# A change to a kernel

A Trainium2 kernel in raw Bass for eight cores. Each change is traced through the code before it is run; then its result is given, and at the end why.

## The inputs

From the reference program:

~~~python
D_MODEL = 2048
BATCH = 4
SEQ = 2048
DEPTH = 1
DA_HEADS = 8
DA_HEAD_DIM = 64
D_ATTN = DA_HEADS * 2 * DA_HEAD_DIM
ROPE_THETA = 500000.0
ROT_DIM = DA_HEAD_DIM // 4
Q_BLOCK = 128
D_CONV = 1024
CONV_WIDTH = 31
NORM_EPS = 1e-6
SUBLN_EPS = 1e-5
LN_EPS = 1e-5
SPLITS = (D_ATTN, D_ATTN, D_ATTN, D_ATTN, 2 * D_CONV, D_CONV, D_MODEL, D_MODEL)
D_IN = D_ATTN * 4 + 2 * D_CONV + D_CONV + 2 * D_MODEL
kernel_name = 'hybrid_diffattn_conformer_gated_merge'
def setup_inputs(seed: int = 0) -> dict:
    key = jax.random.key(seed)
    ks = jax.random.split(key, 20)
    f32 = jnp.float32
    L = DEPTH
    def nrm(k, shape, scale):
        return jax.random.normal(k, shape, f32) * scale
    return {
        'x': jax.random.normal(ks[0], (BATCH, SEQ, D_MODEL), f32),
        'norm_pre_w': 1.0 + nrm(ks[1], (L, D_MODEL), 0.01),
        'w_in': nrm(ks[2], (L, D_MODEL, D_IN), D_MODEL ** -0.5),
        'lambda_q1': nrm(ks[3], (L, DA_HEAD_DIM), 0.1),
        'lambda_k1': nrm(ks[4], (L, DA_HEAD_DIM), 0.1),
        'lambda_q2': nrm(ks[5], (L, DA_HEAD_DIM), 0.1),
        'lambda_k2': nrm(ks[6], (L, DA_HEAD_DIM), 0.1),
        'subln_w': 1.0 + nrm(ks[7], (L, 2 * DA_HEAD_DIM), 0.01),
        'w_o_attn': nrm(ks[8], (L, D_ATTN, D_MODEL), D_ATTN ** -0.5),
        'b_glu': nrm(ks[9], (L, 2 * D_CONV), 0.01),
        'w_dw': nrm(ks[10], (L, CONV_WIDTH, D_CONV), CONV_WIDTH ** -0.5),
        'b_dw': nrm(ks[11], (L, D_CONV), 0.01),
        'ln_g': 1.0 + nrm(ks[12], (L, D_CONV), 0.01),
        'ln_b': nrm(ks[13], (L, D_CONV), 0.01),
        'w_pw2': nrm(ks[14], (L, D_CONV, D_MODEL), D_CONV ** -0.5),
        'b_pw2': nrm(ks[15], (L, D_MODEL), 0.01),
        'w_out': nrm(ks[16], (L, D_MODEL, D_MODEL), D_MODEL ** -0.5),
        'norm_post_w': 1.0 + nrm(ks[17], (L, D_MODEL), 0.01),
    }
~~~

## The kernel

This version passes the check below. Parts that the changes do not touch are left out, as marked.

~~~python
import collections
import math
from contextlib import ExitStack
import numpy as np
import ml_dtypes
import concourse.bass as bass
import concourse.mybir as mybir
from concourse.bass_utils import run_bass_kernel_spmd
F32 = mybir.dt.float32
BF16 = mybir.dt.bfloat16
I32 = mybir.dt.int32
AF = mybir.ActivationFunctionType
ALU = mybir.AluOpType
AX = mybir.AxisListType
D = 2048
S = 2048
NB = 4
DIN = 11264
C_Q, C_K, C_V, C_ZA, C_GLU, C_ZC, C_GA, C_GC = 0, 1024, 2048, 3072, 4096, 6144, 7168, 9216
LAM_INIT = 0.8 - 0.6 * math.exp(-0.3 * 0)
ROPE_THETA = 500000.0
CF_BGLU, CF_BDW, CF_LNG, CF_LNB, CF_BPW2, CF_WPRE, CF_SUBLN, CF_N = 0, 16, 24, 32, 40, 56, 72, 200
CW_N = 512
CB_ID, CB_TRI, CB_P32, CB_N = 0, 128, 256, 288
FAMILY = {"glu_v": ("gluT", "gluA", "gluU"), "root_v": ("rs", "dg", "dgx"), "sumsq_v": ("s1", "s2"),
# ... lines 26 to 31 left out
COUNTED_ON = {piece: name for name, pieces in FAMILY.items() for piece in pieces}
class Book:
    def __init__(self, nc, es, sems, known=None):
        self.nc, self.es, self.sems, self.known = nc, es, sems, known
        self.now, self.at = {}, {}
    def sem(self, name):
        if name not in self.sems:
            self.sems[name] = self.es.enter_context(self.nc.semaphore(name))
        return self.sems[name]
    def step(self, name, key, by):
        assert (name,) + key not in self.at, (name, key)
        on = COUNTED_ON.get(name, name)
        self.now[on] = self.now.get(on, 0) + by
        self.at[(name,) + key] = self.now[on]
        return self.sem(on), by
    def done(self, name, *key):
        return self.step(name, key, 1)
    def landed(self, name, *key):
        return self.step(name, key, 16)
    def made(self, name, *key):
        return COUNTED_ON.get(name, name), self.known[(name,) + key] if self.known is not None else 0
class Lane:
    def __init__(self, eng, book):
        self.eng, self.book, self.passed = eng, book, {}
    def wait_ge(self, name, value):
        if value > self.passed.get(name, 0):
            self.passed[name] = value
            self.eng.wait_ge(self.book.sem(name), value)
def panel_cols():
    def rng(c, n=256):
        return list(range(c, c + n))
    def dims(c, j):
        return [c + 64 * hc + 8 * jj + d for jj in (2 * j, 2 * j + 1) for hc in range(16) for d in range(8)]
    p = [rng(C_GLU + 128 * c, 128) + rng(C_GLU + 1024 + 128 * c, 128) for c in range(8)]
    p += [rng(C_ZA + 256 * g) for g in range(4)]
    p += [dims(C_Q, j) for j in range(4)] + [dims(C_K, j) for j in range(4)]
    p += [rng(C_V), rng(C_V + 256), rng(C_ZC), rng(C_V + 512), rng(C_ZC + 256), rng(C_V + 768), rng(C_ZC + 512), rng(C_ZC + 768)]
    for k in range(8):
        p += [rng(C_GA + 256 * k), rng(C_GC + 256 * k)]
    return p
P_GLU, P_ZA, P_Q0, P_Q, P_K0, P_K, P_F = 0, 8, 12, 13, 16, 17, 28
P_V = (20, 21, 23, 25)
P_ZC = (22, 24, 26, 27)
LAST = {0: 2, 1: 2, 2: 3}
ND = 144
class Half:
    def __init__(self, half):
        self.half = half
        if half == 0:
            self.first, self.no, self.halo, self.nx = 0, 1152, 0, 0
            self.xg = ((0, 384), (384, 384), (768, 384))
            self.xtg = ()
            self.fg = ((0, 384), (384, 384), (768, 384))
            self.slots = ((0, 2), (2, 2), (4, 2), (6, 2), (8, 1))
            self.fill = ((('v', 1), ('z', 0, 1)), (('v', 2), ('z', 2)), (('z', 3), ('v', 3), ('z', 4)), (('z', 5, 6, 7),))
        else:
            self.first, self.no, self.halo, self.nx = 1152, 896, 32, 1152
            self.xg = ((0, 288), (288, 320), (608, 320))
            self.xtg = tuple((160 * k, 160) for k in range(7))
            self.fg = ((0, 448), (448, 448))
            self.slots = ((0, 1), (1, 2), (3, 2), (5, 2))
            self.fill = ((('v', 1), ('z', 0)), (('z', 1), ('v', 2)), (('z', 2, 3), ('v', 3)), (('z', 4, 5, 6, 7),))
        self.nh = self.no + self.halo
        self.nu = self.no + 32
        self.nt = self.no // 128
        self.nk = (self.no + self.nx) // 128
        self.kg = [(self.halo + c, n, self.first + c, True) for c, n in self.fg]
        if self.nx:
            self.kg += [(c, 384, c, False) for c in (0, 384, 768)]
    def steps(self):
        out = []
        for si, (q0, nq) in enumerate(self.slots):
            t0 = self.first // 128 + q0
            lst = []
            if nq == 2:
                lst.append([(t0, 0, 256, 0, True), (t0 + 1, 128, 128, 256, True)])
                lst += [[(k, 0, 256, 0, False), (k + 1, 0, 256, 256, False)] for k in range(0, t0, 2)]
            else:
                r = t0 % 4
                ent = [(t0 - r + i, 0, 128, 128 * i, False) for i in range(r)] + [(t0, 0, 128, 128 * r, True)]
                lst.append(ent)
                lst += [[(k + i, 0, 128, 128 * i, False) for i in range(4)] for k in range(0, t0 - r, 4)]
            for n, ent in enumerate(lst):
                out.append((si, q0, nq, ent, n == 0, n == len(lst) - 1))
        return out
class Bump:
    def __init__(self, base, at=0):
        self.base, self.at = base, at
    def bf(self, n):
        v = self.base[:, self.at // 2:self.at // 2 + n]
        self.at += 2 * n
        return v
    def f32(self, n):
        v = self.base[:, self.at // 2:self.at // 2 + 2 * n].bitcast(F32)
        self.at += 4 * n
        return v
    def skip(self, n):
        self.at += n
        return self
def memory(nc, H, ps, mem):
    NO, NH, NU, NX, HALO, NT, NK = H.no, H.nh, H.nu, H.nx, H.halo, H.nt, H.nk
    XM, FM = max(n for _, n in H.xg), max(n for _, n in H.fg)
    NG = len(H.fg)
    KG = H.kg
    half = H.half
    NA = 6
    def sb(name, cols, dt):
        return mem.enter_context(nc.sbuf_tensor("%s%d" % (name, half), [128, cols], dt))[:, :]
    hTo_a = sb("hTo", 16 * NH, BF16)
    hTx_a = sb("hTx", 16 * NX, BF16) if NX else None
    wring = sb("wring", 16384, BF16)
    zoz_a = sb("zoz", NT * 1024, BF16)
    uT_a = sb("uT", 8 * NU, BF16)
    R1 = sb("R1", NH, F32)
    cfs = sb("cfs", CF_N + 2 + 17, F32)
    cbs = sb("cbs", CB_N, BF16)
    small = sb("small", 600, F32)
    nt = small[:, 56:128]
    r1 = sb("r1", 48640 if half == 0 else 38336, BF16)
    hTo = hTo_a.rearrange("p (a n) -> p a n", a=16)
    hTx = hTx_a.rearrange("p (a n) -> p a n", a=16) if NX else None
    uT = uT_a.rearrange("p (c n) -> p c n", c=8)
    zoz = zoz_a.rearrange("p (i n) -> p i n", i=NT)
    ident = cbs[:, CB_ID:CB_ID + 128]
    tri = cbs[:, CB_TRI:CB_TRI + 128]
# ... lines 157 to 176 left out
    ssqh = small[:, 324:396].rearrange("p (h i) -> p h i", h=8)
    rstdh = small[:, 396:468].rearrange("p (h i) -> p h i", h=8)
    onesf = small[:, 468:596]
    ssqp, rstdp = small[:, 324:396], small[:, 396:468]
    ssq4 = small[:, 596:600]
    m = Bump(r1)
    So = m.f32(NH)
    Sx = m.f32(NX) if NX else None
    So_end = m.at
    u4 = m.bf(4 * NU).rearrange("p (j n) -> p j n", j=4)
    wdg = [m.bf(1024).rearrange("p (k n) -> p k n", k=32) for k in range(2)]
    ysq = m.f32(FM)
    md = Bump(r1)
    dgx = [md.f32(128) for k in range(9)] if NX else []
    mq = Bump(r1, So_end)
    xsq = [mq.f32(4 * XM) for k in range(2)]
    m.at = max(m.at, mq.at)
    z_at = m.at
    ta = [m.f32(XM) for k in range(2)]
    tg_b = [m.f32(XM) for k in range(2)]
    mz = Bump(r1, z_at)
    zat = [mz.f32(512) for k in range(2)]
    assert mz.at <= m.at
    dg = [m.f32(128) for k in range(3)]
    rx_at = m.at
    xso = [m.f32(4 * 160).rearrange("p (a n) -> p a n", a=4) for k in range(4)] if NX else []
    Rx = Bump(r1, rx_at).f32(NX) if NX else None
    xs_at = m.at
    s1 = m.f32(NO)
    s2 = m.f32(NO)
    yT = m.f32(8 * NO).rearrange("p (c n) -> p c n", c=8)
    mx = Bump(r1, xs_at)
    xs = [mx.f32(4 * XM) for k in range(7)]
    assert mx.at <= m.at
    cw = m.f32(CW_N)
    w4v = cw[:, 0:256].rearrange("p (c k) -> p c k", c=8)
    lamv = cw[:, 256:512]
    m = Bump(r1, So_end)
    csb = m.f32(2 * FM)
    crs = m.f32(2 * FM)
    rp = [m.f32(2 * FM) for k in range(2)]
    kst = [m.bf(FM) for k in range(4)]
    m = Bump(r1)
    KT = [m.bf(128 * NK) for k in range(2)]
    QT = [m.bf(NO) for k in range(2)]
    VA = [m.bf(NK * 260).rearrange("p (m h e) -> p m h e", m=NK, h=2) for k in range(2)]
    ET = [m.bf(1024).rearrange("p (c n) -> p c n", c=2) for k in range(3)]
# ... lines 224 to 234 left out
    mo = Bump(zoz_a)
    sga, sgc, f1, f2 = (mo.f32(FM) for k in range(4))
    if NX:
        m2 = Bump(hTx_a)
        ozT = m2.bf(8 * NO).rearrange("p (h n) -> p h n", h=8)
        wopb = [m2.bf(4096).rearrange("p (w a n) -> p w a n", w=2, a=8) for k in range(2)]
    else:
        ozT = m.bf(8 * NO).rearrange("p (h n) -> p h n", h=8)
        wopb = [b.bf(4096).rearrange("p (w a n) -> p w a n", w=2, a=8) for b in (m, mo)]
    mi = Bump(zoz_a)
    xs.append(mi.f32(4 * XM))
    xs = [v.rearrange("p (a n) -> p a n", a=4) for v in xs]
    xsq = [v.rearrange("p (a n) -> p a n", a=4) for v in xsq]
    me = Bump(hTo_a)
    xr = [me.f32(D) for k in range(2)]
    ost = [me.f32(D), me.f32(D) if half == 0 else m.f32(D)]
    mu = Bump(uT_a)
    junkG = mu.bf(D)
    wvs = mu.f32(D)
    v = dict(locals())
    names = [k for k in v if k not in ('nc', 'H', 'mem', 'sb', 'm', 'md', 'mq', 'mz', 'mx', 'mo', 'mi', 'me', 'mu', 'm2')]
    return collections.namedtuple('Mem', names)(*[v[k] for k in names])
class Plan:
    def __init__(self, H):
        self.units = []
        self.loaded, self.panel_end = set(), {}
        self.empties = {}
        self.v_event = {}
        self.pairs = [(h,) + st for h in range(8) for st in H.steps()]
        self.takes = self.ropes = self.outs = self.scales = self.vs = 0
        self.subs = {}
        self.order(H)
    def add(self, *unit):
        self.units.append(unit)
    def panel(self, k):
        for n in range(LAST.get(k, k + 3) + 1):
            if n < P_F and n not in self.loaded:
                self.loaded.add(n)
                self.add('w', n, None, self.panel_end.get(n - 4))
    def take(self, ids, event):
        b = ids[self.takes % len(ids)]
        self.takes += 1
        freed = self.empties.get(b)
        self.empties[b] = event
        return b, freed
    def order(self, H):
        add = self.add
        NX, NT, NK, NG, KG = H.nx, H.nt, H.nk, len(H.fg), H.kg
        def own_run(i):
            add('cast', i)
            add('sq', i)
            if i % 4:
                add('sum', i - 1)
            if i % 4 == 3:
                add('sum', i)
        gnum = {}
        def glu(cc, g):
            self.panel(P_GLU + cc)
            gnum[cc, g] = len(gnum)
            add('glu', cc, g, gnum[cc, g])
            if g == 2:
                self.panel_end[cc] = ('gluP', gnum[cc, g], 0)
        def glu_ev(cc, g):
            add('glu_ev', cc, g, gnum[cc, g])
        for i in range(4):
            add('xl', i, None)
        self.loaded.update((0, 1, 2))
        add('w', 0, ('xs1', 1), None)
        add('xl', 4, ('W01', 0))
        for i in range(5, 8):
            add('xl', i, None)
        add('w', 1, ('xs5', 5), None)
        add('w', 2, None, None)
        for i in range(4):
# ... lines 309 to 355 left out
        def oth_run():
            if nx[0] > 0:
                add('xsum', nx[0] - 1)
                if nx[0] + 3 < NP:
                    add('xtl', nx[0] + 3, None)
            if nx[0] < NP:
                add('xcast', nx[0])
            nx[0] += 1
        glu_ev(2, 2)
        nc_ = [0]
        def next_conv():
            c = nc_[0]
            nc_[0] += 1
            add('conv', c)
            if c + 1 < 8:
                add('shift', c + 1)
                add('wd', c + 1)
# ... lines 373 to 401 left out
        def next_epi():
            if epi[0] < 8:
                add('ln', epi[0])
                epi[0] += 1
        def cs_scale(g):
            add('crs', g, self.scales)
            self.scales += 1
        def rope(pk, isq, g):
            self.panel(pk)
            r, o = self.ropes, self.outs
            self.ropes += 1
            self.outs += 2
            t = self.takes
            got = [self.take(all8, ('rp', r, ci)) for ci in range(2)]
            add('rope', pk, isq, g, r, o, t, got)
            self.panel_end[pk] = ('kqP', t + 1)
        def plain(pk, isq, jp, ci, g):
            self.panel(pk)
            o, t = self.outs, self.takes
            self.outs += 1
            b, freed = self.take(all8, ('ko', o))
            add('plain', pk, isq, 2 * jp + ci, ci, g, o, t, b, freed)
            self.panel_end[pk] = ('kqP', t)
# ... lines 425 to 466 left out
            def piece(c, tiles=tiles, box=box):
                if c == 0:
                    box['v'] = self.vs
                    self.vs += 1
                    event = ('vA' if H.half == 0 or self.vs % 2 else 'vD', box['v'])
                    box['b'] = self.take(ids, event)
                    for kt in tiles:
                        self.v_event[g, kt] = event
                    self.panel(P_V[g])
                self.add('v', g, box['v'], tiles, c, box['b'][0], box['b'][1])
                if c == 2 * len(tiles) - 1:
                    self.panel_end[P_V[g]] = ('vP', box['v'])
            out += [lambda c=c, piece=piece: piece(c) for c in range(2 * len(tiles))]
        return out
    def attention(self, H):
        add, pairs = self.add, self.pairs
        NS, NG, NT, NA = len(H.slots), len(H.fg), H.nt, 6
# ... lines 484 to 487 left out
        def spent(e, us):
            now[e] = (max(now['dve'], now['pe']) if e == 'dve' else now['pe']) + us
        def run_first(q):
            _, _, cost, unit = q.pop(0)
            spent('dve', cost)
            add(*unit)
            if unit[0] == 'osc' and unit[2] == NT - 1:
                scaled.add(unit[1])
        def pump():
            while now['dve'] <= now['pe'] + 1.0:
                for q in (urgent, lazy):
                    if q and q[0][1] <= now['pe']:
                        run_first(q)
                        break
                else:
                    return
        def run_zlate(flush=False):
            while zlate:
                unit = zlate.pop(0)
                add(*unit)
                if unit[0] == 'prod':
                    spent('dve', 0.6)
                if not flush:
                    return
        def run_masks():
            while masks:
                add('mask', *masks.pop(0))
                spent('dve', 0.3)
        def qk(n):
            ent = pairs[n][4]
            pb = 2 * (n % 2)
            add('qk', n, (self.empties.get(pb), self.empties.get(pb + 1)))
            self.empties[pb] = self.empties[pb + 1] = ('exp', n)
            spent('pe', sum(x[2] for x in ent) / 1280.0)
            for k, (kt, qo, qn, o, masked) in enumerate(ent):
                if masked:
                    masks.append((n, k, o))
        def pv(n):
            h, si, q0, nq, ent, first, final = pairs[n]
            add('pv', n, [self.empties.get(4 + x) for x in range(nq)] if first else ())
            spent('pe', 0.16 * sum(x[2] // 128 for x in ent))
            if final:
                finalize(n, h, si, q0, nq)
# ... lines 531 to 570 left out
        def turns(h, ids):
            def turn(i0, i1):
                assert h in scaled
                b, freed = self.take(ids, ('tuA' if h % 2 else 'tuD', h, i0))
                add('turn', h, i0, i1, b, freed)
            return [lambda i0=i0: turn(i0, min(i0 + 5, NT)) for i0 in range(0, NT, 5)]
        def zc(cc, g):
            box = {}
            def piece(c):
                if c == 0:
                    box['b'] = self.take(fb, ('zt', cc, g))
                    self.panel(P_ZC[cc // 2])
                add('zc', cc, g, c, box['b'][0], box['b'][1])
                if c == 3:
                    self.panel_end[P_ZC[cc // 2]] = ('zcP', cc, g)
                    run_zlate(True)
                    add('zev', cc, g, box['b'][0])
                    spent('dve', 0.6)
                    zlate.extend((('tanh', cc, g), ('prod', cc, g)))
# ... lines 590 to 635 left out
    def merge_panel(self, n):
        self.add('w', P_F + n, None, self.panel_end[P_F + n - 4])
    def merge(self, H):
        add, NG = self.add, len(H.fg)
# ... lines 640 to 668 left out
        add, NT = self.add, H.nt
# ... lines 670 to 688 left out
def units(n0, n1):
    return [list(range(k, min(k + 2, n1))) for k in range(n0, n1, 2)]
def bank_of(ps):
    def bank(b, n=512, off=0):
        return ps[:, 512 * b + off:512 * b + off + n]
    return bank
def panel_view(M, k):
    slot = k % 4
    return M.wring[:, 4096 * slot:4096 * (slot + 1)].rearrange("p (a n) -> p a n", a=16)
def token_tile(H, M, kt):
    if kt < H.nx // 128:
        return M.hTx[:, :, 128 * kt:128 * kt + 128]
    c = H.halo + 128 * kt - H.nx
    return M.hTo[:, :, c:c + 128]
def group_view(H, M, g):
    c, n, t0, own = H.kg[g]
    if own:
        return M.hTo[:, :, c:c + n], M.R1[:, c:c + n]
    return M.hTx[:, :, c:c + n], M.Rx[:, c:c + n]
def tiles_of(H, g):
    c, n = H.xg[g]
    return [c, c + 128, c + n - 128]
def tensor(eng, H, M, book, plan, ps):
    w, done, made = Lane(eng, book), book.done, book.made
    bank = bank_of(ps)
    NX, NT, NG = H.nx, H.nt, len(H.fg)
    pairs = plan.pairs
    def weights(k, dc):
        w.wait_ge(*made('W%d%d' % (k % 4, dc // 4), k))
    def own_tokens():
        w.wait_ge(*made('castv', 10))
        w.wait_ge(*made('casta', 11))
    def foreign_tokens():
        w.wait_ge(*made('xcastv', 4 * len(H.xtg) - 2))
        w.wait_ge(*made('xcasta', 4 * len(H.xtg) - 1))
        w.wait_ge(*made('halo', 0))
    def projection(pk, ci, g, b, freed, *event):
        wv, (tok, _) = panel_view(M, pk), group_view(H, M, g)
        n = H.kg[g][1]
        (own_tokens if H.kg[g][3] else foreign_tokens)()
        if freed:
            w.wait_ge(*made(*freed))
        for dc in range(16):
            weights(pk, dc)
            mm = eng.matmul(bank(b, n), lhsT=wv[:, dc, 128 * ci:128 * ci + 128], rhs=tok[:, dc, :], start=(dc == 0), stop=(dc == 15))
        mm.then_inc(*done(*event))
    for what, *a in plan.units:
# ... lines 736 to 936 left out
        elif what == 'gmm':
            i, k = a
            IT = 16 * NG
# ... lines 940 to 955 left out
            mm.then_inc(*done('gP', i, k))
def scalar(eng, H, M, book, plan, ps, io):
    w, done, made = Lane(eng, book), book.done, book.made
    bank = bank_of(ps)
    NX, NT, NG, half = H.nx, H.nt, len(H.fg), H.half
    pairs = plan.pairs
    eng.dma_start(out=M.cfs[:, 0:CF_N], in_=io["cf"]).then_inc(*book.landed('cf'))
    eng.dma_start(out=M.cbs, in_=io["cb"]).then_inc(*book.landed('cb'))
    for what, *a in plan.units:
        if what == 'cast':
            i, = a
            g, q = divmod(i, 4)
            c, n = H.xg[g]
            if q % 2:
                w.wait_ge(*made('cf'))
                w.wait_ge(*made('xs%d' % (i % 8), i))
                for k in range(4):
                    cast = eng.activation(out=M.hTo[:, 4 * q + k, c:c + n], in_=M.xs[i % 8][:, k, 0:n], func=AF.Copy,
                                          scale=M.wpre[:, 4 * q + k:4 * q + k + 1])
                cast.then_inc(*done('casta', i))
        elif what == 'sq':
            i, = a
            n = H.xg[i // 4][1]
            w.wait_ge(*made('xs%d' % (i % 8), i))
            if i >= 2:
                w.wait_ge(*made('sum', i - 2, 2 if (i - 2) % 4 else 1))
            eng.activation(out=M.xsq[i % 2][:, :, 0:n], in_=M.xs[i % 8][:, :, 0:n], func=AF.Square).then_inc(*done('sq', i))
        elif what == 'xcast':
            i, = a
            k, q = divmod(i, 4)
            c, n = H.xtg[k]
            xv = M.xso[i % 4]
            w.wait_ge(*made('xso%d' % (i % 4), i))
            if q % 2:
                for k in range(4):
                    cast = eng.activation(out=M.hTx[:, 4 * q + k, c:c + n], in_=xv[:, k, :], func=AF.Copy, scale=M.wpre[:, 4 * q + k:4 * q + k + 1])
                cast.then_inc(*done('xcasta', i))
            w.wait_ge(*made('xcasta' if q % 2 else 'xcastv', i))
            eng.activation(out=xv, in_=xv, func=AF.Square).then_inc(*done('xsq', i))
        elif what == 'fac':
            g, = a
            c0, n = H.xg[g]
            w.wait_ge(*made('fac', g))
            eng.activation(out=M.R1[:, c0:c0 + n], in_=bank(7, n), func=AF.Copy).then_inc(*done('R1', g))
        elif what == 'oth_spread':
            for g in range(3):
                w.wait_ge(*made('spread', g))
                eng.activation(out=M.Rx[:, 384 * g:384 * g + 384], in_=bank(7 - g, 384), func=AF.Copy).then_inc(*done('Rx', g))
        elif what == 'glu_ev':
            cc, g, n = a
# ... lines 1006 to 1023 left out
        elif what == 'za':
            n, g, tiles = a
            w.wait_ge(*made('rs', 'own', 12))
            w.wait_ge(*made('gluU', 23))
            if n >= 2:
# ... lines 1029 to 1033 left out
        elif what == 'stats':
            def banks(b):
                return ps[:, 512 * b:512 * (b + NG)].rearrange("p (g n) -> p g n", g=NG)[:, :, 0:M.FM]
            w.wait_ge(*made('stat', 0, NG - 1))
            eng.activation(out=M.s1.rearrange("p (g n) -> p g n", g=NG), in_=banks(2), func=AF.Copy).then_inc(*done('mu'))
            w.wait_ge(*made('v1'))
            eng.activation(out=M.s2, in_=M.s2, func=AF.Sqrt, bias=M.eps5).then_inc(*done('v2'))
        elif what == 'ln':
            cc, = a
            w.wait_ge(*made('ln', cc, 1))
            eng.activation(out=M.uT[:, cc, 32:H.nu], in_=M.yT[:, cc, :], func=AF.Silu, scale=M.lng[:, cc:cc + 1],
                           bias=M.lnb[:, cc:cc + 1]).then_inc(*done('u2', cc))
        elif what == 'att_begin':
            w.wait_ge(*made('lam', 1, 1))
            eng.activation(out=M.lamt[:, 2:4], in_=M.lamt[:, 0:2], func=AF.Exp).then_inc(*done('lamE'))
            for o in range(plan.outs - 4, plan.outs):
                w.wait_ge(*made('kst%d' % (o % 4), o))
        elif what == 'v':
            g, v, tiles, c, b, freed = a
            if c == 2 * len(tiles) - 1 and (half == 0 or v % 2 == 0):
# ... lines 1054 to 1056 left out
                if g >= 2:
                    w.wait_ge(*made('pv', max(n for n, pr in enumerate(pairs) if pr[0] == 2 * g - 3)))
                for x, kt in enumerate(tiles):
                    ev = eng.activation(out=M.VA[g % 2][:, kt, :, 0:128], in_=bank(b, 256, 256 * x).rearrange("p (h e) -> p h e", h=2),
# ... lines 1061 to 1118 left out
def vector(eng, H, M, book, plan, ps):
    w, done, made = Lane(eng, book), book.done, book.made
    bank = bank_of(ps)
    NX, NT, NG, half, NU = H.nx, H.nt, len(H.fg), H.half, H.nu
    pairs = plan.pairs
    NP = 4 * len(H.xtg)
    def summed(xv, q, sv, name, i):
        eng.tensor_tensor(out=xv[:, 0:2, :], in0=xv[:, 0:2, :], in1=xv[:, 2:4, :], op=ALU.add).then_inc(*done(name, i, 0))
        w.wait_ge(*made(name, i, 0))
        if q == 0:
            eng.tensor_tensor(out=sv, in0=xv[:, 0, :], in1=xv[:, 1, :], op=ALU.add).then_inc(*done(name, i, 1))
        else:
            eng.tensor_tensor(out=sv, in0=sv, in1=xv[:, 0, :], op=ALU.add).then_inc(*done(name, i, 1))
            w.wait_ge(*made(name, i, 1))
            eng.tensor_tensor(out=sv, in0=sv, in1=xv[:, 1, :], op=ALU.add).then_inc(*done(name, i, 2))
# ... lines 1134 to 1159 left out
    for what, *a in plan.units:
        if what == 'cast':
            i, = a
            g, q = divmod(i, 4)
            c, n = H.xg[g]
            if q % 2 == 0:
                w.wait_ge(*made('cf'))
                w.wait_ge(*made('xs%d' % (i % 8), i))
                eng.tensor_tensor(out=M.hTo[:, 4 * q:4 * q + 4, c:c + n], in0=M.xs[i % 8][:, :, 0:n],
                                  in1=M.wpre[:, 4 * q:4 * q + 4].unsqueeze(2).to_broadcast([128, 4, n]), op=ALU.mult).then_inc(*done('castv', i))
        elif what == 'sum':
            i, = a
            g, q = divmod(i, 4)
            c, n = H.xg[g]
            w.wait_ge(*made('sq', i))
            summed(M.xsq[i % 2][:, :, 0:n], q, M.So[:, c:c + n], 'sum', i)
        elif what == 'xcast':
# ... lines 1177 to 1183 left out
        elif what == 'xsum':
            i, = a
            k, q = divmod(i, 4)
            c, n = H.xtg[k]
            w.wait_ge(*made('xsq', i))
            summed(M.xso[i % 4], q, M.Sx[:, c:c + n], 'xsum', i)
        elif what == 'halo0':
# ... lines 1191 to 1258 left out
                    eng.tensor_tensor(out=M.s2[:, hc], in0=M.s2[:, hc], in1=M.ysq[:, 0:n], op=ALU.add).then_inc(*done('s2', m))
# ... lines 1260 to 1272 left out
            def grouped(v):
                return v.rearrange("p (g n) -> p g n", g=NG)
# ... lines 1275 to 1471 left out
def gpsimd(eng, H, M, book, plan, io):
    w, done, made, landed = Lane(eng, book), book.done, book.made, book.landed
    for what, *a in plan.units:
        if what == 'w':
            k, gate, ended = a
            slot = k % 4
            if gate:
                w.wait_ge(*made(*gate))
            if ended:
                w.wait_ge(*made(*ended))
            for c in range(4):
                eng.dma_start(out=M.wring[:, 4096 * slot + 1024 * c:4096 * slot + 1024 * (c + 1)],
                              in_=io["wp"][k, :, 1024 * c:1024 * (c + 1)]).then_inc(*landed('W%d%d' % (slot, c), k))
        elif what == 'wop':
            pi, ended = a
            w.wait_ge(*made(*ended))
            if not H.nx:
                w.wait_ge(*made('u2', 7))
                w.wait_ge(*made('neglam'))
            eng.dma_start(out=M.wopb[pi % 2].rearrange("p w a n -> p (w a n)"), in_=io["wop"][pi]).then_inc(*landed('wop%d' % (pi % 2), pi))
        elif what == 'zev':
            cc, g, b = a
            c0, n = H.fg[g]
            w.wait_ge(*made('u2', cc))
            w.wait_ge(*made('zt', cc, g))
            eng.tensor_tensor(out=M.zw[g % 2][:, 0:n], in0=M.uT[:, cc, 32 + c0:32 + c0 + n], in1=M.zt[g % 2][:, 0:n], op=ALU.mult).then_inc(*done('zw', cc, g))
        elif what == 'woutA':
            q, = a
            w.wait_ge(*made('mT', 0))
            eng.dma_start(out=M.woutA[:, 4 * q:4 * q + 4, :].rearrange("p a n -> p (a n)"), in_=io["wout"][q]).then_inc(*landed('woutA%d' % q))
        elif what == 'woutB':
            q, ended = a
            w.wait_ge(*made(*ended))
            eng.dma_start(out=M.wring[:, 4096 * q:4096 * (q + 1)], in_=io["wout"][4 + q]).then_inc(*landed('woutB%d' % q))
def sync(eng, H, M, book, plan, io):
    w, made, landed = Lane(eng, book), book.made, book.landed
    NX, NT, NG, NU = H.nx, H.nt, len(H.fg), H.nu
    ksw = io["ks"].rearrange("h (c j d) n -> j (h c) d n", c=2, j=8, d=8)
    qsw = io["qs"].rearrange("h (c j d) n -> j (h c) d n", c=2, j=8, d=8)
    def piece(base, c, n, q):
        at = (base + c) * D + 512 * n * q
        return io["xf"][at:at + 512 * n].rearrange("(p a n) -> p a n", p=128, a=4)
    def scratch(isq, j, g, o):
        c, n, t0, own = H.kg[g]
        at = t0 - H.first if isq else t0
        w.wait_ge(*made('ko', o))
        eng.dma_start(out=(qsw if isq else ksw)[j][:, :, at:at + n], in_=M.kst[o % 4][:, 0:n]).then_inc(*landed('kst%d' % (o % 4), o))
    for what, *a in plan.units:
        if what == 'xl':
            i, gate = a
            g, q = divmod(i, 4)
            c, n = H.xg[g]
            if gate:
                w.wait_ge(*made(*gate))
            if i >= 8:
                w.wait_ge(*made('casta' if i % 2 else 'castv', i - 8))
                w.wait_ge(*made('sq', i - 8))
            eng.dma_start(out=M.xs[i % 8][:, :, 0:n], in_=piece(0, c, n, q)).then_inc(*landed('xs%d' % (i % 8), i))
        elif what == 'xtl':
            i, gate = a
            k, q = divmod(i, 4)
            c, n = H.xtg[k]
            if gate:
                w.wait_ge(*made(*gate))
            if i >= 4:
                w.wait_ge(*made('xsum', i - 4, 2 if q else 1))
            eng.dma_start(out=M.xso[i % 4], in_=piece(H.nh, c, n, q)).then_inc(*landed('xso%d' % (i % 4), i))
        elif what == 'cw':
            eng.dma_start(out=M.cw, in_=io["cw"]).then_inc(*landed('cw'))
        elif what == 'glu_ev':
            cc, g, n = a
            if g == 2:
                if H.halo == 0:
                    w.wait_ge(*made('init', 4))
                w.wait_ge(*made('gluU', n))
                eng.dma_start(out=io["usc"][cc, :, 0:NU], in_=M.uT[:, cc, :]).then_inc(*landed('usc%d' % cc))
        elif what == 'shift':
            cc, = a
# ... lines 1550 to 1553 left out
            for i in range(4):
                eng.dma_start(out=M.u4[32 * i:32 * i + 32, :, 0:NU - 3], in_=v[:, :, i:i + NU - 3]).then_inc(*landed('u4', cc, i))
        elif what == 'csl':
            g, c = a
            n = H.kg[g][1]
            w.wait_ge(*made('cv', 8 * NG - 1))
            if c:
                w.wait_ge(*made('crs', c - 1))
            eng.dma_start(out=M.csb[:, 0:2 * n], in_=io["cst"][g, :, 0:2 * n]).then_inc(*landed('csb', c))
        elif what == 'rope':
            pk, isq, g, r, o, t, got = a
            scratch(isq, 0, g, o)
            scratch(isq, 1, g, o + 1)
        elif what == 'plain':
            pk, isq, j, ci, g, o, t, b, freed = a
            scratch(isq, j, g, o)
        elif what == 'load_head':
            h, = a
            if h >= 2:
                w.wait_ge(*made('qk', max(n for n, pr in enumerate(plan.pairs) if pr[0] == h - 2)))
            else:
                for o in range(plan.outs - 4, plan.outs):
                    w.wait_ge(*made('kst%d' % (o % 4), o))
            eng.dma_start(out=M.KT[h % 2], in_=io["ks"][h, :, 0:128 * H.nk]).then_inc(*landed('KT%d' % (h % 2), h))
            eng.dma_start(out=M.QT[h % 2], in_=io["qs"][h, :, 0:H.no]).then_inc(*landed('QT%d' % (h % 2), h))
        elif what == 'wvec':
            w.wait_ge(*made('mP', 16 * NG - 1))
            eng.dma_start(out=M.wvs, in_=io["wvec"]).then_inc(*landed('wvec'))
        elif what == 'gload':
            i, = a
            w.wait_ge(*made('mH', 16 * NG - 1, 1))
            if i >= 2:
                w.wait_ge(*made('g2', i - 2, 1))
            eng.dma_start(out=M.xr[i % 2], in_=io["xr"][128 * i:128 * i + 128, :]).then_inc(*landed('xr%d' % (i % 2), i))
        elif what == 'gout':
            i, = a
            for hh in range(2):
                w.wait_ge(*made('g2', i, hh))
                eng.dma_start(out=io["out"][i * 128:(i + 1) * 128, 1024 * hh:1024 * hh + 1024],
                              in_=M.ost[i % 2][:, 1024 * hh:1024 * hh + 1024]).then_inc(*landed('out%d%d' % (i % 2, hh), i))
        elif what == 'gend':
            i = NT - 1
# ... lines 1596 to 1603 left out
def build_once(counts):
    nc = bass.Bass("TRN2", target_bir_lowering=False)
    def dram(name, shape, dt, kind="ExternalInput"):
        return nc.dram_tensor(name, shape, dt, kind=kind).ap()
    half_d = dram("half", [1, 1], I32)
    io = {"xf": dram("xf", [S * D], F32),
          "xr": dram("xr", [1152, D], F32),
          "wp": dram("wp", [44, 128, 4096], F32),
          "wop": dram("wop", [8, 128, 4096], F32),
          "wout": dram("wout", [8, 128, 4096], F32),
          "cf": dram("cf", [128, CF_N], F32),
# ... lines 1615 to 1618 left out
          "out": dram("out", [1152, D], F32, kind="ExternalOutput"),
          "usc": dram("usc", [8, 128, 1184], BF16, kind="Internal"),
          "ks": dram("ks", [8, 128, S], BF16, kind="Internal"),
          "qs": dram("qs", [8, 128, 1152], BF16, kind="Internal")}
    with ExitStack() as es:
        ps = es.enter_context(nc.psum_tensor("ps", [128, 4096], F32))[:, :]
        sems, sides = {}, []
        for half in range(2):
            with ExitStack() as mem:
                H = Half(half)
                sides.append((H, memory(nc, H, ps, mem), Book(nc, es, sems, counts[half] if counts else None), Plan(H)))
        def both(eng, program):
            half = eng.value_load(half_d[0:1, 0:1])
            with eng.If(half < 1):
                program(sides[0])
            with eng.Else():
                program(sides[1])
        with nc.Block() as block:
            @block.tensor
            def _(eng):
                both(eng, lambda s: tensor(eng, s[0], s[1], s[2], s[3], ps))
            @block.scalar
            def _(eng):
                both(eng, lambda s: scalar(eng, s[0], s[1], s[2], s[3], ps, io))
            @block.vector
            def _(eng):
                both(eng, lambda s: vector(eng, s[0], s[1], s[2], s[3], ps))
            @block.gpsimd
            def _(eng):
                both(eng, lambda s: gpsimd(eng, s[0], s[1], s[2], s[3], io))
            @block.sync
            def _(eng):
                both(eng, lambda s: sync(eng, s[0], s[1], s[2], s[3], io))
    return nc, [s[2].at for s in sides]
def build():
    counts = build_once(None)[1]
    return build_once(counts)[0]
def host_consts(inputs, H):
    cf = np.zeros((128, CF_N), np.float32)
    inv = (ROPE_THETA ** (-np.arange(0, 16, 2, dtype=np.float64) / 16)).astype(np.float32)
    cst = np.zeros((5, 128, 896), np.float32)
    for g, (c, n, t0, own) in enumerate(H.kg):
# ... lines 1661 to 1663 left out
        cst[g, :, 0:2 * n] = np.tile(cs.transpose(2, 0, 1), (16, 1, 1)).reshape(128, 2 * n)
# ... lines 1665 to 1671 left out
    cw = np.zeros((128, CW_N), np.float32)
# ... lines 1673 to 1677 left out
    cb = np.zeros((128, CB_N), np.float32)
    cb[:, CB_ID:CB_ID + 128] = np.eye(128)
    cb[:, CB_TRI:CB_TRI + 128] = np.arange(128)[:, None] <= np.arange(128)[None, :]
    cb[:, CB_P32:CB_P32 + 32] = np.tile(np.eye(32), (4, 1))
    return cf, cw, cb.astype(ml_dtypes.bfloat16), cst
def feature_major(x, groups):
    out = []
    for c, n in groups:
        v = x[c:c + n].reshape(n, 4, 4, 128).transpose(1, 3, 2, 0)
        out.append(np.ascontiguousarray(v).reshape(-1))
    return np.concatenate(out)
def make_in_maps(inputs):
# ... lines 1690 to 1703 left out
    for core in range(8):
        b = core // 2
        H = Half(core % 2)
        lo = H.first - H.halo
        xf = np.zeros(S * D, np.float32)
        own = feature_major(x[b, lo:lo + H.nh], H.xg)
        xf[0:own.size] = own
        if H.nx:
            oth = feature_major(x[b], H.xtg)
            xf[own.size:own.size + oth.size] = oth
        xr = np.zeros((1152, D), np.float32)
        xr[0:H.no] = x[b, H.first:H.first + H.no]
        cf, cw, cb, cst = host_consts(npin, H)
# ... lines 1717 to 1719 left out
def kernel(**inputs):
    nc = build()
    maps = make_in_maps(inputs)
    res = run_bass_kernel_spmd(nc, maps, core_ids=list(range(8)))
    out = np.empty((NB, S, D), np.float32)
    for core in range(8):
        H = Half(core % 2)
        out[core // 2, H.first:H.first + H.no] = np.asarray(res.results[core]["out"], np.float32)[0:H.no]
    return out
~~~

## The check

Each version is built for the chip and then run in the instruction-level simulator with its race detector on. The run must end, and the outputs must be finite and agree with the reference within bounds. A version can fail by a data race, a semaphore race, a deadlock, NaN or inf, wrong values, a read of memory that it has not written, or a refusal by the build. The simulator fills memory that was never written with NaN and refuses most reads of bytes that still belong to an earlier tile.

## Change 1, to the kernel above

~~~diff
--- before.py
+++ after.py
@@ -74,6 +74,7 @@
 P_ZC = (22, 24, 26, 27)
 LAST = {0: 2, 1: 2, 2: 3}
 ND = 144
+X0_N, X0_W = 6, 768
 class Half:
     def __init__(self, half):
         self.half = half
@@ -95,9 +96,18 @@
         self.nu = self.no + 32
         self.nt = self.no // 128
         self.nk = (self.no + self.nx) // 128
+        self.x0 = {}
+        for q in range(4):
+            a, b = 4 * self.xg[0][1] * q, 4 * self.xg[0][1] * (q + 1)
+            if b <= X0_N * X0_W:
+                self.x0[q] = list(range(a // X0_W, -(-b // X0_W)))
         self.kg = [(self.halo + c, n, self.first + c, True) for c, n in self.fg]
         if self.nx:
             self.kg += [(c, 384, c, False) for c in (0, 384, 768)]
+    def came(self, i):
+        if i in self.x0:
+            return [('x0%d' % d, 0) for d in self.x0[i]]
+        return [('xs%d' % (i % 8), i)]
     def steps(self):
         out = []
         for si, (q0, nq) in enumerate(self.slots):
@@ -128,7 +138,7 @@
     def skip(self, n):
         self.at += n
         return self
-def memory(nc, H, ps, mem):
+def memory(nc, H, ps, mem, cfs, cbs):
     NO, NH, NU, NX, HALO, NT, NK = H.no, H.nh, H.nu, H.nx, H.halo, H.nt, H.nk
     XM, FM = max(n for _, n in H.xg), max(n for _, n in H.fg)
     NG = len(H.fg)
@@ -137,17 +147,15 @@
     NA = 6
     def sb(name, cols, dt):
         return mem.enter_context(nc.sbuf_tensor("%s%d" % (name, half), [128, cols], dt))[:, :]
+    r1 = sb("r1", 48640 if half == 0 else 38336, BF16)
     hTo_a = sb("hTo", 16 * NH, BF16)
     hTx_a = sb("hTx", 16 * NX, BF16) if NX else None
     wring = sb("wring", 16384, BF16)
     zoz_a = sb("zoz", NT * 1024, BF16)
     uT_a = sb("uT", 8 * NU, BF16)
     R1 = sb("R1", NH, F32)
-    cfs = sb("cfs", CF_N + 2 + 17, F32)
-    cbs = sb("cbs", CB_N, BF16)
     small = sb("small", 600, F32)
     nt = small[:, 56:128]
-    r1 = sb("r1", 48640 if half == 0 else 38336, BF16)
     hTo = hTo_a.rearrange("p (a n) -> p a n", a=16)
     hTx = hTx_a.rearrange("p (a n) -> p a n", a=16) if NX else None
     uT = uT_a.rearrange("p (c n) -> p c n", c=8)
@@ -180,13 +188,24 @@
     ssqp, rstdp = small[:, 324:396], small[:, 396:468]
     ssq4 = small[:, 596:600]
     m = Bump(r1)
+    s1 = m.f32(NO)
+    s2 = m.f32(NO)
+    yT = m.f32(8 * NO).rearrange("p (c n) -> p c n", c=8)
+    x0 = Bump(r1).f32(16 * H.xg[0][1])
+    mx = Bump(r1)
+    xs = [mx.f32(4 * XM) for k in range(7)]
+    assert mx.at <= m.at
+    cw = m.f32(CW_N)
+    w4v = cw[:, 0:256].rearrange("p (c k) -> p c k", c=8)
+    lamv = cw[:, 256:512]
+    So_at = m.at
     So = m.f32(NH)
     Sx = m.f32(NX) if NX else None
     So_end = m.at
     u4 = m.bf(4 * NU).rearrange("p (j n) -> p j n", j=4)
     wdg = [m.bf(1024).rearrange("p (k n) -> p k n", k=32) for k in range(2)]
     ysq = m.f32(FM)
-    md = Bump(r1)
+    md = Bump(r1, So_at)
     dgx = [md.f32(128) for k in range(9)] if NX else []
     mq = Bump(r1, So_end)
     xsq = [mq.f32(4 * XM) for k in range(2)]
@@ -201,16 +220,7 @@
     rx_at = m.at
     xso = [m.f32(4 * 160).rearrange("p (a n) -> p a n", a=4) for k in range(4)] if NX else []
     Rx = Bump(r1, rx_at).f32(NX) if NX else None
-    xs_at = m.at
-    s1 = m.f32(NO)
-    s2 = m.f32(NO)
-    yT = m.f32(8 * NO).rearrange("p (c n) -> p c n", c=8)
-    mx = Bump(r1, xs_at)
-    xs = [mx.f32(4 * XM) for k in range(7)]
-    assert mx.at <= m.at
-    cw = m.f32(CW_N)
-    w4v = cw[:, 0:256].rearrange("p (c k) -> p c k", c=8)
-    lamv = cw[:, 256:512]
+    assert m.at <= (97280 if half == 0 else 76672)
     m = Bump(r1, So_end)
     csb = m.f32(2 * FM)
     crs = m.f32(2 * FM)
@@ -243,7 +253,11 @@
         wopb = [b.bf(4096).rearrange("p (w a n) -> p w a n", w=2, a=8) for b in (m, mo)]
     mi = Bump(zoz_a)
     xs.append(mi.f32(4 * XM))
-    xs = [v.rearrange("p (a n) -> p a n", a=4) for v in xs]
+    def piece(i):
+        n = H.xg[i // 4][1]
+        v = x0[:, 4 * n * i:4 * n * (i + 1)] if i < 4 else xs[i % 8][:, 0:4 * n]
+        return v.rearrange("p (a n) -> p a n", a=4)
+    xp = [piece(i) for i in range(12)]
     xsq = [v.rearrange("p (a n) -> p a n", a=4) for v in xsq]
     me = Bump(hTo_a)
     xr = [me.f32(D) for k in range(2)]
@@ -252,7 +266,7 @@
     junkG = mu.bf(D)
     wvs = mu.f32(D)
     v = dict(locals())
-    names = [k for k in v if k not in ('nc', 'H', 'mem', 'sb', 'm', 'md', 'mq', 'mz', 'mx', 'mo', 'mi', 'me', 'mu', 'm2')]
+    names = [k for k in v if k not in ('nc', 'H', 'mem', 'sb', 'm', 'md', 'mq', 'mz', 'mx', 'mo', 'mi', 'me', 'mu', 'm2', 'piece')]
     return collections.namedtuple('Mem', names)(*[v[k] for k in names])
 class Plan:
     def __init__(self, H):
@@ -297,9 +311,10 @@
         def glu_ev(cc, g):
             add('glu_ev', cc, g, gnum[cc, g])
         for i in range(4):
-            add('xl', i, None)
+            if i not in H.x0:
+                add('xl', i, None)
         self.loaded.update((0, 1, 2))
-        add('w', 0, ('xs1', 1), None)
+        add('w', 0, ('x02', 0), None)
         add('xl', 4, ('W01', 0))
         for i in range(5, 8):
             add('xl', i, None)
@@ -959,8 +974,6 @@
     bank = bank_of(ps)
     NX, NT, NG, half = H.nx, H.nt, len(H.fg), H.half
     pairs = plan.pairs
-    eng.dma_start(out=M.cfs[:, 0:CF_N], in_=io["cf"]).then_inc(*book.landed('cf'))
-    eng.dma_start(out=M.cbs, in_=io["cb"]).then_inc(*book.landed('cb'))
     for what, *a in plan.units:
         if what == 'cast':
             i, = a
@@ -968,18 +981,20 @@
             c, n = H.xg[g]
             if q % 2:
                 w.wait_ge(*made('cf'))
-                w.wait_ge(*made('xs%d' % (i % 8), i))
+                for load in H.came(i):
+                    w.wait_ge(*made(*load))
                 for k in range(4):
-                    cast = eng.activation(out=M.hTo[:, 4 * q + k, c:c + n], in_=M.xs[i % 8][:, k, 0:n], func=AF.Copy,
+                    cast = eng.activation(out=M.hTo[:, 4 * q + k, c:c + n], in_=M.xp[i][:, k, :], func=AF.Copy,
                                           scale=M.wpre[:, 4 * q + k:4 * q + k + 1])
                 cast.then_inc(*done('casta', i))
         elif what == 'sq':
             i, = a
             n = H.xg[i // 4][1]
-            w.wait_ge(*made('xs%d' % (i % 8), i))
+            for load in H.came(i):
+                w.wait_ge(*made(*load))
             if i >= 2:
                 w.wait_ge(*made('sum', i - 2, 2 if (i - 2) % 4 else 1))
-            eng.activation(out=M.xsq[i % 2][:, :, 0:n], in_=M.xs[i % 8][:, :, 0:n], func=AF.Square).then_inc(*done('sq', i))
+            eng.activation(out=M.xsq[i % 2][:, :, 0:n], in_=M.xp[i], func=AF.Square).then_inc(*done('sq', i))
         elif what == 'xcast':
             i, = a
             k, q = divmod(i, 4)
@@ -1164,8 +1179,9 @@
             c, n = H.xg[g]
             if q % 2 == 0:
                 w.wait_ge(*made('cf'))
-                w.wait_ge(*made('xs%d' % (i % 8), i))
-                eng.tensor_tensor(out=M.hTo[:, 4 * q:4 * q + 4, c:c + n], in0=M.xs[i % 8][:, :, 0:n],
+                for load in H.came(i):
+                    w.wait_ge(*made(*load))
+                eng.tensor_tensor(out=M.hTo[:, 4 * q:4 * q + 4, c:c + n], in0=M.xp[i],
                                   in1=M.wpre[:, 4 * q:4 * q + 4].unsqueeze(2).to_broadcast([128, 4, n]), op=ALU.mult).then_inc(*done('castv', i))
         elif what == 'sum':
             i, = a
@@ -1503,6 +1519,18 @@
             q, ended = a
             w.wait_ge(*made(*ended))
             eng.dma_start(out=M.wring[:, 4096 * q:4096 * (q + 1)], in_=io["wout"][4 + q]).then_inc(*landed('woutB%d' % q))
+def first_x(eng, x0, sides, io):
+    for d in range(X0_N):
+        load = eng.dma_start(out=x0[:, X0_W * d:X0_W * (d + 1)], in_=io["xf"][128 * X0_W * d:128 * X0_W * (d + 1)].rearrange("(p n) -> p n", p=128))
+        for s in sides:
+            sem, by = s[2].landed('x0%d' % d, 0)
+        load.then_inc(sem, by)
+def first_tables(eng, cfs, cbs, sides, io):
+    for out, src, name in ((cfs[:, 0:CF_N], io["cf"], 'cf'), (cbs, io["cb"], 'cb')):
+        load = eng.dma_start(out=out, in_=src)
+        for s in sides:
+            sem, by = s[2].landed(name)
+        load.then_inc(sem, by)
 def sync(eng, H, M, book, plan, io):
     w, made, landed = Lane(eng, book), book.made, book.landed
     NX, NT, NG, NU = H.nx, H.nt, len(H.fg), H.nu
@@ -1524,9 +1552,10 @@
             if gate:
                 w.wait_ge(*made(*gate))
             if i >= 8:
-                w.wait_ge(*made('casta' if i % 2 else 'castv', i - 8))
-                w.wait_ge(*made('sq', i - 8))
-            eng.dma_start(out=M.xs[i % 8][:, :, 0:n], in_=piece(0, c, n, q)).then_inc(*landed('xs%d' % (i % 8), i))
+                for k in (i - 8, min(i - 7, 3)):
+                    w.wait_ge(*made('casta' if k % 2 else 'castv', k))
+                    w.wait_ge(*made('sq', k))
+            eng.dma_start(out=M.xp[i], in_=piece(0, c, n, q)).then_inc(*landed('xs%d' % (i % 8), i))
         elif what == 'xtl':
             i, gate = a
             k, q = divmod(i, 4)
@@ -1569,6 +1598,7 @@
             scratch(isq, j, g, o)
         elif what == 'load_head':
             h, = a
+            w.wait_ge(*made('u2', 7))
             if h >= 2:
                 w.wait_ge(*made('qk', max(n for n, pr in enumerate(plan.pairs) if pr[0] == h - 2)))
             else:
@@ -1622,11 +1652,13 @@
           "qs": dram("qs", [8, 128, 1152], BF16, kind="Internal")}
     with ExitStack() as es:
         ps = es.enter_context(nc.psum_tensor("ps", [128, 4096], F32))[:, :]
+        cfs = es.enter_context(nc.sbuf_tensor("cfs", [128, CF_N + 2 + 17], F32))[:, :]
+        cbs = es.enter_context(nc.sbuf_tensor("cbs", [128, CB_N], BF16))[:, :]
         sems, sides = {}, []
         for half in range(2):
             with ExitStack() as mem:
                 H = Half(half)
-                sides.append((H, memory(nc, H, ps, mem), Book(nc, es, sems, counts[half] if counts else None), Plan(H)))
+                sides.append((H, memory(nc, H, ps, mem, cfs, cbs), Book(nc, es, sems, counts[half] if counts else None), Plan(H)))
         def both(eng, program):
             half = eng.value_load(half_d[0:1, 0:1])
             with eng.If(half < 1):
@@ -1639,6 +1671,7 @@
                 both(eng, lambda s: tensor(eng, s[0], s[1], s[2], s[3], ps))
             @block.scalar
             def _(eng):
+                first_tables(eng, cfs, cbs, sides, io)
                 both(eng, lambda s: scalar(eng, s[0], s[1], s[2], s[3], ps, io))
             @block.vector
             def _(eng):
@@ -1648,6 +1681,7 @@
                 both(eng, lambda s: gpsimd(eng, s[0], s[1], s[2], s[3], io))
             @block.sync
             def _(eng):
+                first_x(eng, sides[1][1].x0, sides, io)
                 both(eng, lambda s: sync(eng, s[0], s[1], s[2], s[3], io))
     return nc, [s[2].at for s in sides]
 def build():
@@ -1707,6 +1741,9 @@
         lo = H.first - H.halo
         xf = np.zeros(S * D, np.float32)
         own = feature_major(x[b, lo:lo + H.nh], H.xg)
+        n0 = 4 * H.xg[0][1]
+        rows = own[0:512 * n0].reshape(4, 128, n0).transpose(1, 0, 2).reshape(128, 4 * n0)[:, 0:X0_N * X0_W]
+        own[0:128 * X0_N * X0_W] = rows.reshape(128, X0_N, X0_W).transpose(1, 0, 2).reshape(-1)
         xf[0:own.size] = own
         if H.nx:
             oth = feature_major(x[b], H.xtg)
~~~

### Trace

1. The diff, hunk by hunk.
- `X0_N, X0_W = 6, 768`: six loads of 768 fp32 columns.
- `Half.x0` and `came(i)`: which of the six loads carry piece i, and which semaphore a reader waits on.
- `memory`: takes `cfs` and `cbs` as arguments, allocates `r1` first, and puts `s1`, `s2`, `yT`, `xs`, `cw` at byte 0 of `r1`, with `So` and the rest behind them. `dgx` moves to `So_at`. New views are `x0` and `xp`.
- `Plan.order`: skips `xl` for pieces in `H.x0`; the gate of `w 0` becomes `('x02', 0)`.
- `scalar`: table loads leave; `cast` and `sq` read `xp[i]` after `came(i)`. `vector`: `cast` likewise.
- `first_x` and `first_tables`: DMAs issued before the branch on `half`.
- `sync`: `xl` for i >= 8 waits on two pieces; `load_head` gains a wait on `u2` 7.
- `build_once`: `cfs` and `cbs` live in `es`. `make_in_maps`: reorders the start of `xf`.

2. Which loads carry which piece? Half 0: n = 384, a piece has 1536 columns and ends at 1536, 3072, 4608, 6144. The test `b <= 4608` keeps 0, 1, 2 with loads [0,1], [2,3], [4,5]; piece 3 keeps its `xl`. Half 1: n = 288, 1152 columns, ends 1152, 2304, 3456, 4608, so all four are kept with [0,1], [1,2], [3,4], [4,5]. Piece 1 is columns 1152 to 2303, and loads 1 and 2 cover 768 to 2303. The lists cover every byte.

3. Does the host put matching data there? n0 = 1536 or 1152. `own[0:512*n0]` becomes (4,128,n0), then 128 rows of 4*n0, cut to 4608 columns and written as 6 blocks of (128,768). That fills 589,824 elements. `first_x` reads `xf[128*768*d : 128*768*(d+1)]` with p outermost, the same order. In half 1, 512*1152 = 589,824 is exactly group 0. In half 0, piece 3 begins at 512*384*3 = 589,824, untouched, and `piece(0, c, n, 3)` starts there. The transposed reshape copies, so the assignment does not overwrite its own source. The data agree.

4. Do the six loads hit the right address in both halves? `first_x` uses `sides[1][1].x0`, a view of half 1's `r1`. `cfs` and `cbs` stand before both, and `r1` is now the first tensor of each `mem`, which closes before the next opens. Half 0's larger `r1` thus starts where half 1's does, if the allocation goes on from the same mark. The printed order supports that, and the two halves already share memory by this closing.

5. Does the semaphore count match? `for s in sides` calls `landed('x0%d' % d, 0)` in both books. The semaphore comes from shared `sems`, each book records 16, and only one `then_inc` is issued. The Trainium skill says only the full 16 means the data landed and asks for one semaphore per DMA in flight; six names give that. `xs0` in half 1 now first counts at piece 8 as 16, and the second build takes its values from `at`. `cf` and `cb` follow the same form. Six more semaphores stand against the 256 on the core, of which some are reserved; the total is not printed in full.

6. Slot reuse by pieces 8 to 11. Half 1 has `XM` = 320: `xs[0]` is floats 0 to 1279, over pieces 0 and 1; `xs[1]` 1280 to 2559 over 1 and 2; `xs[2]` 2560 to 3839 over 2 and 3; `xs[3]` 3840 to 5119 over 3. The loop `for k in (i - 8, min(i - 7, 3))` gives (0,1), (1,2), (2,3), (3,3), each with the cast and `sq`. Exact. Can the wider wait stall? `sq 3` needs `sum 1`, which needs `sq 1`; nothing there needs piece 8. Pieces 4 to 6 begin at byte 20480, above x0's 18432 end, and piece 7 is in `zoz`.

7. Space in `r1`, half 1, in bytes. `s1`, `s2`, `yT`: 3584 + 3584 + 28672 = 35840; seven `xs` of 5120 are also 35840, so the assert holds. `cw` to 37888, `So` 3712 and `Sx` 4608 to 46208, `u4` 7424, `wdg` 4096, `ysq` 1792 to 59520, `ta` and `tg_b` 5120 to 64640, `dg` to 66176, `xso` 10240 to 76416. The limit is 76672. Half 0: `cw` ends at 48128, and the rest ends at 75520 of 97280. Rope's buffers from `So_end` end at 64128 in half 1, below `Rx` at 66176.

8. Attention buffers still start at byte 0, now over `s1`, `s2` and `yT`. Half 1: KT to 8192, QT to 11776, VA to 28416, ET to 34560; `yT` is 7168 to 35840. Can KT or QT land while the `ln` Silu still reads `yT`? `load_head` waits on `made('u2', 7)`, the last Silu, itself behind the vector's `ln` work. Closed.

9. Can VA or ET overwrite `yT` too early? ScalarE writes ET and the `vA` copies behind its own `ln` units, provided those precede `att_begin`; its queue is in order. In half 1 the odd `v` units are `vD`, written by VectorE, which is another engine than the Silu reader. ScalarE finishes `lamE` in `att_begin`, and a `neglam` step exists that depends on it; if VectorE passes that first, every earlier Silu is done. VectorE's own `att_begin` and `v` lines are left out, as is the initial fill of VA, so this is not guessed further.

10. Higher attention buffers now lie over `csb`, `rp`, `kst`, `Rx` rather than `yT`. The DMA reads of `kst` are awaited by ScalarE's `att_begin` and by `load_head`; `csb` and `rp` belong to the rope work before that. Half 0's `wop` waits on `u2` 7 and `neglam`. The writes in the left-out views cannot be checked.

11. Could the new `load_head` wait close a cycle? It already waits for the last four `kst` stores, hence all ropes. `ln` needs conv and stats, none of them fed by KT. Only an `ln` queued behind the first exp would lock; the placement of `next_epi` is left out, and no printed line puts it there.

12. Names: `xp[i]` is [128,4,n], legal where `xs` slices stood. `piece` is excluded from the tuple names, `dgx` follows `So`, and `w 0`'s gate `x02` exists in both books. The `cf` table lands before use because `cf` is still awaited by both casts.

13. Weighing: no printed line gives a certain fault. The riskiest access is VA over `yT`, closed on ScalarE by queue order and, for the head loads, by `w.wait_ge(*made('u2', 7))`; VectorE's share rests on left-out lines. Forecast: the check passes, with a data race as the remaining chance.

Verdict before the run: it passes the check (chance of passing: 72 in 100).

### Result

The version read memory that it had not written, or went out of bounds.

~~~text
RuntimeError: Attempt to read data for sbuf tensor r10 (id: 8) accessed memory that's potentially conflicting with
  - r11 (line 149, 
~~~

## Trying a fix

The cut message says that a read through `r10`, half 0's `r1`, met bytes conflicting with `r11`, half 1's, allocated at line 149, the return of `sb`. `first_x` writes 18432 bytes per partition through `sides[1][1].x0`, a view of `r11`, on every core. Half 0's `cast` and `sq` then read those bytes through `xp`, a view of `r10`. Equal addresses do not hand over ownership. The new `first_x` call set it off. Writer and reader need one tensor. A common `r1` of 97280 bytes does not simply fit: half 1 affords 76672 beside its other buffers. Both halves' buffers total exactly 211296 bytes, so one tensor of 105648 bf16 columns, cut in the present order, suffices. `cfs` and `cbs` are already common.

~~~diff
--- before.py
+++ after.py
@@ -147,5 +147,5 @@
     NA = 6
     def sb(name, cols, dt):
-        return mem.enter_context(nc.sbuf_tensor("%s%d" % (name, half), [128, cols], dt))[:, :]
+        return mem.bf(cols) if dt == BF16 else mem.f32(cols)
     r1 = sb("r1", 48640 if half == 0 else 38336, BF16)
     hTo_a = sb("hTo", 16 * NH, BF16)
@@ -1655,9 +1655,9 @@
         cfs = es.enter_context(nc.sbuf_tensor("cfs", [128, CF_N + 2 + 17], F32))[:, :]
         cbs = es.enter_context(nc.sbuf_tensor("cbs", [128, CB_N], BF16))[:, :]
+        arena = es.enter_context(nc.sbuf_tensor("arena", [128, 105648], BF16))[:, :]
         sems, sides = {}, []
         for half in range(2):
-            with ExitStack() as mem:
-                H = Half(half)
-                sides.append((H, memory(nc, H, ps, mem, cfs, cbs), Book(nc, es, sems, counts[half] if counts else None), Plan(H)))
+            H = Half(half)
+            sides.append((H, memory(nc, H, ps, Bump(arena), cfs, cbs), Book(nc, es, sems, counts[half] if counts else None), Plan(H)))
         def both(eng, program):
             half = eng.value_load(half_d[0:1, 0:1])
~~~

The early loads and both halves' readers now go through one tensor, `arena`, with `r1` at its start for each half. Every size is a multiple of 32 bytes, so offsets and the total stay as they were, and no wait changes. New risks are the row of 105648 elements and bitcasts of nested slices, both small. The larger risk is a race that the first fault hid, for instance over `yT` from VectorE's left-out lines. Chance of passing: 73 in 100.

The patched version failed with a data race.

~~~text
RaceCondition: Single-core race (core 0)
WRITE(arena) without proper synchronization with prior op READ(arena) which is Activation instruction #152, but this WRITE is only synchronized with Activation instructions through #151.
Prior Instruction I-18363 : ACT Activation out=[dt.bfloat16@arena_set+92704:[[105648, 128], [1, 1152]]] in=[dt.float32@arena_set+2304:[[52824, 128], [1, 1152]], dt.float32@cfs_set+32:[[219, 128], [1, 1]], dt.float32@cfs_set+24:[[219, 128], [1, 1]], 0] func=ActivationFunctionType.Silu  update:S[u2]++1
Current Instruction I-18385 : ACT Activation out=[dt.bfloat16@arena_set+4608:[[105648, 128], [130, 2], [1, 128]]] in=[dt.float32@ps_set:[[4096, 128], [1, 256]], 0, dt.float32@arena_set+52240:[[52824, 128], [1, 1]], 0] func=ActivationFunctionType.Copy 
~~~

### A second try, on top of the first

The ownership message is gone; a race that it hid now shows. In half 0, I-18363 is `ln` 0's Silu reading `yT` from byte 9216 (2304 floats times 4). I-18385 is a `v` copy writing `VA` from bfloat16 element 4608, also byte 9216. Change 1 moved `s1`, `s2` and `yT` to byte 0 of `r1`, under `KT`, `QT`, `VA` and `ET`. Both instructions are ScalarE's, yet its queue order does not count here: nothing on that lane waits for `u2`. The 22 numbers between them fit seven more `ln` units, `att_begin` and one wait, so the copy likely follows all Silus. ScalarE must wait for `u2` 7 in `att_begin`. VectorE's `vD` copies and likely its fill of `VA` need the same wait, so it goes there too.

~~~diff
--- before.py
+++ after.py
@@ -1060,4 +1060,5 @@
                            bias=M.lnb[:, cc:cc + 1]).then_inc(*done('u2', cc))
         elif what == 'att_begin':
+            w.wait_ge(*made('u2', 7))
             w.wait_ge(*made('lam', 1, 1))
             eng.activation(out=M.lamt[:, 2:4], in_=M.lamt[:, 0:2], func=AF.Exp).then_inc(*done('lamE'))
@@ -1174,4 +1175,6 @@
     eng.memset(M.eps5, 1e-5).then_inc(*done('init', 3))
     for what, *a in plan.units:
+        if what == 'att_begin':
+            w.wait_ge(*made('u2', 7))
         if what == 'cast':
             i, = a
~~~

Each Silu follows VectorE's `ln` step, so `u2` 7 also covers VectorE's own work on `yT`, and both lanes pass it before attention writes. No semaphore, count or byte is added. A deadlock would need an `ln` behind `att_begin`, which the instruction numbers speak against. What remains is a fill of `VA` placed before `att_begin` in left-out lines, or another pair newly overlapped in the left-out views, in either half. Chance of passing: 72 in 100.

The patched version passed the check.

The run confirms that the shared `arena` and the waits for `u2` 7 together satisfy the check; the patched version was not run on a chip. Both messages are gone and change 1 is kept; ScalarE and VectorE now wait for the last Silu at `att_begin`, as change 1 already made `load_head` do. No run shows whether a chip could let ScalarE's later copy overwrite `yT` before its earlier Silu has read it. VectorE's wait guesses at left-out lines; no run tested it alone, and the order through `lamE` may already suffice. "The 22 numbers between them" is false: 21 lie between I-18363 and I-18385.

## Why change 1 failed

The rule that decides the first fault is the check's own: most reads of bytes that still belong to another tile are refused. Before the change each half loaded its first pieces through its own tensor and read them through it, so two owners of one address did no harm.

The second fault has another rule: the detector asks for a wait or an explicit drain between a compute instruction's read and a later write of the same bytes, even on one engine. Before the change half 0's `yT` began at byte 36608 of `r1`, past the end of `ET` at 24720, so `VA` never met it. The trace's step 9 took the queue's order for that wait.

On a chip the addresses would agree if both `r1` start at the same mark, and the layout matches, so the first objection is the checker's only; not run.

The trace in hindsight. Step 4 went wrong. It asked only whether the two views have the same address: "Half 0's larger `r1` thus starts where half 1's does". "the two halves already share memory by this closing" was true, but earlier each arm wrote through its own names before reading. The stated check, held against `sides[1][1].x0` as writer and half 0's `M.xp[i]` as reader, would have shown it before the run. The same diff lifts `cfs` and `cbs` into `es` for their shared loads and leaves `r1` inside `mem`.

Step 12 called `xp[i]` legal by shape alone. Step 9 found the right pair, `VA` over `yT`, but let "its queue is in order" close it on ScalarE; the first try's run reported a race there, and the patched version waits for `u2` 7 on that lane. Step 10 said that the higher attention buffers no longer meet `yT`. In half 0 `ET` ends at byte 24720, inside `yT`, which runs from 9216 to 46080, so unless left-out lines move `m`, the views placed behind `ET` begin over `yT` as well. Step 13 was false in saying that no printed line gives a certain fault, since `first_x(eng, sides[1][1].x0, sides, io)` does. Its remaining chance, a data race, was real, but it too called ScalarE "closed". In step 7 the recounted sum of 76416 bytes holds.

To carry over. When a load is moved ahead of a branch to serve both arms, check that each arm reads it through the tensor it was written through; an equal address under another allocation does not satisfy this check. When a layout moves, look for a wait behind each new overlap, on one engine too: queue order alone did not satisfy the race detector.
